# A change to a kernel

A Trainium2 kernel in raw Bass. Each change is traced through the code before it is run; then its result is given, and at the end why.

## The inputs

From the reference program:

~~~python
D_MODEL = 1024
BATCH = 1
SEQ = 256
DEPTH = 2
N_MIXERS = 2
N_SSD_LAYERS = (DEPTH + 1) // 2
N_HGRN_LAYERS = DEPTH // 2
NORM_EPS = 1e-6
SSD_EXPAND = 2
SSD_D_INNER = SSD_EXPAND * D_MODEL
SSD_HEAD_DIM = 64
SSD_N_HEADS = SSD_D_INNER // SSD_HEAD_DIM
SSD_N_GROUPS = 4
SSD_HEADS_PER_GROUP = SSD_N_HEADS // SSD_N_GROUPS
SSD_D_STATE = 128
SSD_CONV_WIDTH = 4
SSD_CONV_DIM = SSD_D_INNER + 2 * SSD_N_GROUPS * SSD_D_STATE
SSD_IN_DIM = SSD_D_INNER + SSD_CONV_DIM + SSD_N_HEADS
SSD_NORM_GROUP = SSD_D_INNER // SSD_N_GROUPS
SSD_CHUNK = 128
HGRN_EXPAND = 128
HGRN_N_HEADS = D_MODEL // HGRN_EXPAND
HGRN_K_DIM = HGRN_EXPAND
HGRN_V_DIM = D_MODEL // HGRN_N_HEADS
HGRN_FORGET_DIM = HGRN_N_HEADS * HGRN_K_DIM
HGRN_IN_DIM = 2 * HGRN_FORGET_DIM + 2 * D_MODEL
HGRN_CHUNK = 64
PEER_N_KEYS = 128
PEER_N_EXPERTS = PEER_N_KEYS * PEER_N_KEYS
PEER_N_HEADS = 8
PEER_D_QUERY = 256
PEER_D_HALF = PEER_D_QUERY // 2
PEER_TOPK = 16
PEER_TOKEN_BLOCK = 128
~~~

The reference program's inputs, by name, type and shape:

~~~text
x: float32 [1, 256, 1024]
mix_norm_g: float32 [2, 1024]
ffn_norm_g: float32 [2, 1024]
final_norm_g: float32 [1024]
ssd_w_in: float32 [1, 1024, 5152]
ssd_conv_w: float32 [1, 4, 3072]
ssd_conv_b: float32 [1, 3072]
ssd_dt_bias: float32 [1, 32]
ssd_a_log: float32 [1, 32]
ssd_d_skip: float32 [1, 32]
ssd_norm_g: float32 [1, 2048]
ssd_w_out: float32 [1, 2048, 1024]
hgrn_w_in: float32 [1, 1024, 4096]
hgrn_lb_logits: float32 [2, 1024]
hgrn_norm_g: float32 [1, 128]
hgrn_w_out: float32 [1, 1024, 1024]
peer_w_query: float32 [2, 1024, 2048]
peer_sub_keys: float32 [2, 8, 2, 128, 128]
peer_u: float32 [2, 16384, 1024]
peer_v: float32 [2, 16384, 1024]
~~~

## The kernel

This version passes the check below. Parts that the changes do not touch are left out, as marked.

~~~python
from contextlib import ExitStack
import concourse.bass as bass
from concourse import mybir
F32 = mybir.dt.float32
F32R = mybir.dt.float32r
U32 = mybir.dt.uint32
ALU = mybir.AluOpType
ACT = mybir.ActivationFunctionType
AX = mybir.AxisListType
P = 128
D = 1024
KC = D // P
T = 256
NB = T // P
TILE = KC * P
EPS = 1e-6
SSD_TILES = 40
CONV = 24
XT = 16
HEADS = 32
GROUPS = 4
HGRN_HEADS = 8
HCHUNK = 64
PH = 8
KEYS = 128
TOPK = 16
RAW = 4
SPL = 4
BANKS = 4
STREAM = [("ssd_in", SSD_TILES), ("ssd_out", 16), ("q0", 16), ("u0", 128), ("v0", 128),
          ("hgrn_in", 32), ("hgrn_out", 8), ("q1", 16), ("u1", 128), ("v1", 128)]
FIRST, POOL_LO, DVE_LO = {}, {}, {}
EVAC = {}
# ... lines 34 to 42 left out
COUNT = dict(STREAM)
STAGES = [n for n, _ in STREAM]
PAR = {}
# ... lines 46 to 50 left out
NPAR = _at
LEVELS = [1, 2, 4, 8, 16, 32, 64]
CON = {"ident": 0, "iota": 1, "tri": 2, "lev": 3}
NCON = 3 + len(LEVELS)
IN_STREAM = 3
ACTS = {"ssd_in": 1, "y0": 2, "y1": 3, "q0": 4, "hgrn_in": 5, "hgrn_out": 6, "q1": 7}
SCRATCH0 = 72
def trunk(nc, x_t, par, con, w_dt, weights, sub_keys, out_t):
    ctx = ExitStack()
    def sb(name, shape, dt=F32):
        return ctx.enter_context(nc.sbuf_tensor(name, shape, dt))
    def sem(name):
        return ctx.enter_context(nc.semaphore(name))
    with ctx:
# ... lines 65 to 74 left out
        ones = sb("ones", [P, P])
# ... lines 76 to 81 left out
        var = sb("var", [P, T])
# ... lines 83 to 87 left out
        bank = [ctx.enter_context(nc.psum_tensor(f"bank{i}", [P, 512], F32)) for i in range(8)]
        flat = big[:, :, :].rearrange("p a b -> p (a b)")
        def work(at, n, m=1):
            v = flat[:, at:at + n]
            return v if m == 1 else v.rearrange("p (m n) -> p m n", m=m)
        def par_at(name, i=0, rows=P):
            a = PAR[name][0] + i
            return pars[0:rows, a:a + 1]
        def acc(m):
            return bank[4 + m // 2][:, (m % 2) * T:(m % 2 + 1) * T]
        raw_in = [sem(f"raw_in{r}") for r in range(RAW)]
        hi_done = sem("hi_done")
        lo_pool = sem("lo_pool")
        lo_dve = sem("lo_dve")
        mm_done = sem("mm_done")
        evac = sem("evac")
        x_in = sem("x_in")
        par_in = sem("par_in")
        tri_in = sem("tri_in")
        lev_in = sem("lev_in")
        keys_in = sem("keys_in")
        stored = sem("stored")
        ones_set = sem("ones_set")
        sq_done = sem("sq_done")
        ms_done = sem("ms_done")
        var_done = sem("var_done")
        sd_done = sem("sd_done")
        hn_done = sem("hn_done")
        hhi_done = sem("hhi_done")
        hlo_done = sem("hlo_done")
        x_done = sem("x_done")
        own = sem("own")
        pads = sem("pads")
        conv_step = sem("conv_step")
        conv_act = sem("conv_act")
# ... lines 123 to 185 left out
        sq = work(0, 2048, KC)
        hn = work(2048, 2048, KC)
        zs = work(0, 4096, XT)
        xc = work(4096, 6144, CONV)
        pad = work(10240, CONV * (T + 3), CONV)
# ... lines 191 to 236 left out
        def level_bank(n, b):
            return bank[4 * (n % 2 if n > IN_STREAM else 1) + b]
        lst = small
        def rounds(eng, name, body, first=True, last=False):
            n = COUNT[name] // RAW
            a, b = int(first), n - int(last)
            if first:
                body(0)
            if b > a:
                with eng.Fori(a, b) as i:
                    body(i)
            if last:
                body(n - 1)
        block = ctx.enter_context(nc.Block())
        @block.sync
        def _(sp):
            sp.dma_start(pars[:, :], par).then_inc(par_in, 16)
            sp.dma_start(x[:, :, :], x_t).then_inc(x_in, 16)
            sp.dma_start(ident[:, :], con[CON["ident"]]).then_inc(par_in, 16)
            sp.dma_start(iota[:, :], con[CON["iota"]]).then_inc(par_in, 16)
            sp.dma_start(wdt[:, :, :], w_dt).then_inc(par_in, 16)
            sp.dma_start(tri, con[CON["tri"]]).then_inc(tri_in, 16)
            def load(name, i, r, before):
                if before is not None:
                    lo, count = before
                    sp.wait_ge(lo, count)
                sp.dma_start(raw[:, r, :, :], weights[name][RAW * i + r]
                             .rearrange("p (k c) -> p k c", k=KC)).then_inc(raw_in[r], 16)
            prev = None
            for name in STAGES:
                v = name[0] == "v"
                lo, at = (lo_dve, DVE_LO) if v else (lo_pool, POOL_LO)
                if name in ("q0", "q1"):
                    sp.wait_ge(hlo_done, 2 * ACTS["y1" if name == "q0" else "hgrn_out"])
                    sp.dma_start(sk, sub_keys[int(name[1])]).then_inc(keys_in, 16)
                def body(i):
                    for r in range(RAW):
                        if isinstance(i, int) and i == 0:
                            before = None
                            if prev is not None:
                                plo, pat = (lo_dve, DVE_LO) if prev[0] == "v" else (lo_pool, POOL_LO)
                                before = plo, pat[prev] + COUNT[prev] - RAW + r + 1
                        else:
                            before = lo, at[name] + RAW * i + r - RAW + 1
                        load(name, i, r, before)
                if name == "hgrn_in":
                    body(0)
                    sp.wait_ge(x_done, 2)
                    sp.dma_start(lev, con[CON["lev"]:NCON].rearrange("n p q -> p n q")).then_inc(lev_in, 16)
                    with sp.Fori(1, COUNT[name] // RAW) as i:
                        body(i)
                else:
                    rounds(sp, name, body)
                prev = name
            for e in range(2):
                ks = slice(4 * e, 4 * e + 4)
                sp.wait_ge(hn_done, 9 + e)
                sp.dma_start(out_t[:, ks, :], hn[:, ks, :]).then_inc(stored, 16)
            sp.wait_ge(stored, 32)
        @block.gpsimd
        def _(pool):
            nc.gpsimd.memset(pad[:, :, 0:3], 0.0).then_inc(pads, 1)
            def lo(name, i, r):
                g = FIRST[name] + RAW * i + r
                pool.wait_ge(hi_done, g + 1)
                nc.gpsimd.tensor_tensor(wlo[:, r, :, :], raw[:, r, :, :], whi[:, r, :, :].bitcast(F32),
                                        ALU.subtract).then_inc(lo_pool, 1)
            def los(name, a=0):
                with pool.Fori(a, COUNT[name] // RAW) as i:
                    for r in range(RAW):
                        lo(name, i, r)
            for layer in range(2):
                if layer == 0:
                    los("ssd_in")
                    los("ssd_out")
                else:
                    for r in range(RAW):
                        lo("hgrn_in", 0, r)
                    pool.wait_ge(x_done, 2)
                    nc.gpsimd.memset(reset, 1.0).then_inc(hset, 1)
                    nc.gpsimd.memset(att, 0.0).then_inc(hset, 1)
                    pool.wait_ge(hset, 2)
                    nc.gpsimd.memset(reset.rearrange("p h (c l) -> p (h c) l", l=HCHUNK)[:, :, 0:1],
                                     0.0).then_inc(hset, 1)
                    los("hgrn_in", 1)
                    los("hgrn_out")
                los(f"q{layer}")
                los(f"u{layer}")
                pool.wait_ge(lt_v, layer + 1)
                def differences(i):
                    for q in range(4):
                        if not (isinstance(i, int) and i == 0 and layer == 0):
                            pool.wait_ge(ohb_done, 64 * layer + 4 * i + q - 3)
                        n = 4 * i + q
                        nc.gpsimd.tensor_tensor(
                            dif[q], iota[:, :].unsqueeze(1).to_broadcast([P, 5, P]),
                            fives[:, bass.ds(n, 1), :].rearrange("p a b -> p (a b)").unsqueeze(2)
                            .to_broadcast([P, 5, P]), ALU.subtract).then_inc(dif_done, 1)
                differences(0)
                with pool.Fori(1, 16) as i:
                    differences(i)
                name = f"v{layer}"
                def c_lo(i):
                    for r in range(RAW):
                        j = RAW * i + r
                        pool.wait_ge(chi, 128 * layer + j + 1)
                        nc.gpsimd.tensor_tensor(hlo[:, r, :], big[:, bass.ds(j, 1), :].rearrange("p a b -> p (a b)"),
                                                hhi[:, r, :].bitcast(F32), ALU.subtract).then_inc(clo, 1)
                with pool.Fori(0, 32) as i:
                    c_lo(i)
        @block.scalar
        def _(act):
            def hi(g, r):
                act.wait_ge(raw_in[r], 16 * (g // RAW + 1) if isinstance(g, int) else 4 * (g - r) + 16)
                if not isinstance(g, int) or g >= SPL:
                    act.wait_ge(mm_done, g - SPL + 1)
                nc.scalar.activation(whi[:, r, :, :], raw[:, r, :, :], ACT.Copy).then_inc(hi_done, 1)
            def stream(name, out, a=0, b=None, last=False):
                def body(i, end=False):
                    for r in range(RAW):
                        g = FIRST[name] + RAW * i + r
                        if not end or r < 2:
                            hi(g + 2, (r + 2) % RAW)
                        out(RAW * i + r, r, g)
                b = COUNT[name] // RAW if b is None else b
                if a == 0 and name == "ssd_in" or b - a == 1:
                    body(a)
                    a += 1
                if b - int(last) > a:
                    with act.Fori(a, b - int(last)) as i:
                        body(i)
                if last:
                    body(b - 1, end=True)
            def copy_to(dst):
                def out(t, r, g):
                    act.wait_ge(mm_done, g + 1)
                    nc.scalar.activation(dst(t), bank[r][:, 0:T], ACT.Copy).then_inc(evac, 1)
                return out
            def col(t):
                return big[:, bass.ds(t, 1), :].rearrange("p a b -> p (a b)")
            def norm(n, ready, value):
                nc.scalar.preload_act_table(ACT.Sqrt)
                act.wait_ge(ready, value)
                nc.scalar.activation(sq, x[:, :, :], ACT.Square).then_inc(sq_done, 1)
                act.wait_ge(var_done, n + 1)
                nc.scalar.activation(rstd[:, :], var[:, :], ACT.Sqrt).then_inc(sd_done, 1)
            def acts_hi(src, ready, *values):
                for e in range(2):
                    act.wait_ge(ready, values[e])
                    nc.scalar.activation(hhi[:, 4 * e:4 * e + 4, :], src[:, 4 * e:4 * e + 4, :],
                                         ACT.Copy).then_inc(hhi_done, 1)
            hi(0, 0)
            hi(1, 1)
            norm(0, x_in, 16)
            acts_hi(hn, hn_done, 1, 2)
            act.wait_ge(par_in, 64)
            act.wait_ge(dt_v, 1)
            nc.scalar.activation(small[0:HEADS, 1, :], small[0:HEADS, 1, :], ACT.Exp).then_inc(dt_a, 1)
            nc.scalar.activation(aexp[:, :], par_at("a_log", 0, HEADS), ACT.Exp).then_inc(dt_a, 1)
            act.wait_ge(lb_v, 1)
            nc.scalar.activation(lbt[:, 0:2, :], lbt[:, 0:2, :], ACT.Exp).then_inc(lb_a, 1)
            act.wait_ge(dt_v, 2)
            nc.scalar.activation(small[0:HEADS, 3, :], small[0:HEADS, 2, :], ACT.Ln).then_inc(dt_a, 1)
            act.wait_ge(dt_v, 3)
            nc.scalar.activation(small[0:HEADS, 3, 0:P], small[0:HEADS, 3, 0:P], ACT.Exp).then_inc(dt_a, 1)
            nc.scalar.preload_act_table(ACT.Silu)
            def to_pad(t):
                return pad[:, bass.ds(t, 1), 3:T + 3].rearrange("p a b -> p (a b)")
            def conv_silu(i):
                act.wait_ge(conv_step, 16 * i + 16)
                v = xc[:, bass.ds(4 * i, 4), :]
                nc.scalar.activation(v, v, ACT.Silu).then_inc(conv_act, 1)
            stream("ssd_in", copy_to(to_pad), 0, CONV // RAW)
            for q in range(CONV // 4 - 2):
                conv_silu(q)
            stream("ssd_in", copy_to(lambda t: col(t - CONV)), CONV // RAW)
            for q in range(CONV // 4 - 2, CONV // 4):
                conv_silu(q)
            act.wait_ge(evac, SSD_TILES)
            nc.scalar.activation(zs, zs, ACT.Silu).then_inc(z_act, 1)
            for q in range(HEADS // 2):
                act.wait_ge(seg_v, q + 1)
# ... lines 419 to 426 left out
            for g in range(GROUPS):
                nc.scalar.activation(state[:, g, :], bank[4 + g][:, :], ACT.Copy).then_inc(st_a, 1)
            nc.scalar.preload_act_table(ACT.Sqrt)
            def y_square(g):
                act.wait_ge(y_v, g + 1)
                nc.scalar.activation(ysquare[g], xc[:, 4 * g:4 * g + 4, :], ACT.Square).then_inc(ysq, 1)
            def y_root(e):
                act.wait_ge(yvar, e + 1)
                v = yvars[:, 2 * e:2 * e + 2, :]
                nc.scalar.activation(v, v, ACT.Sqrt).then_inc(ysd, 1)
            def out_hi(i):
                for r in range(RAW):
                    hi(FIRST["ssd_out"] + RAW * i + r + 2, (r + 2) % RAW)
            for g in range(3):
                y_square(g)
            y_root(0)
            acts_hi(xc[:, 0:KC, :], yn, 1, 2)
            y_square(3)
            out_hi(0)
            y_root(1)
            out_hi(1)
            act.wait_ge(mm_done, FIRST["ssd_out"] + KC)
            acts_hi(xc[:, KC:XT, :], yn, 3, 4)
            with act.Fori(2, 4) as i:
                out_hi(i)
            for layer in range(2):
                if layer == 1:
                    norm(2, x_done, 2)
                    acts_hi(hn, hn_done, 5, 6)
                    def level(n):
                        act.wait_ge(lev_v, n + 1)
                        nc.scalar.activation(ebuf[n % 2], ebuf[n % 2], ACT.Exp).then_inc(lev_a, 1)
                    nc.scalar.preload_act_table(ACT.Sigmoid)
                    stream("hgrn_in", copy_to(col), 0, 3)
                    act.wait_ge(evac, EVAC["hgrn_in"] + KC)
                    nc.scalar.activation(sig, fr, ACT.Sigmoid).then_inc(hg_a, 1)
                    nc.scalar.activation(kr, fr, ACT.Sigmoid, scale=-1.0).then_inc(hg_a, 1)
                    stream("hgrn_in", copy_to(col), 3, 4)
                    nc.scalar.preload_act_table_set("natural_log_exp_and_others")
                    act.wait_ge(hg_v, 1)
# ... lines 467 to 475 left out
                    for n in range(IN_STREAM, len(LEVELS) + 1):
                        level(n)
                    act.wait_ge(evac, EVAC["hgrn_out"])
                    nc.scalar.activation(gr, gr, ACT.Silu).then_inc(hg_a, 1)
                    nc.scalar.preload_act_table(ACT.Sqrt)
                    act.wait_ge(lev_mm, len(LEVELS) + 2)
# ... lines 482 to 486 left out
                    for b in range(4):
                        act.wait_ge(o_mm, b + 1)
                        nc.scalar.activation(osquare[:, 2 * b:2 * b + 2, :],
                                             bank[b][:, :].rearrange("p (h l) -> p h l", h=2),
                                             ACT.Square).then_inc(osq, 1)
                    act.wait_ge(ovar, 1)
                    nc.scalar.activation(oroot, oroot, ACT.Sqrt).then_inc(osd, 1)
                    acts_hi(on_t, on, 2, 4)
                    with act.Fori(0, 2) as i:
                        for r in range(RAW):
                            hi(FIRST["hgrn_out"] + RAW * i + r + 2, (r + 2) % RAW)
                if layer == 0:
                    norm(1, x_done, 1)
                else:
                    norm(3, evac, EVAC["q1"])
                acts_hi(hn, hn_done, 4 * layer + 3, 4 * layer + 4)
                stream(f"q{layer}", copy_to(lambda t: col(t + SCRATCH0)))
                for n in range(2 * 4):
                    act.wait_ge(sc_mm, 8 * layer + n + 1)
                    b, m = divmod(n, 4)
                    nc.scalar.activation(sc[:, b, 4 * m:4 * m + 4, :],
                                         bank[4 + n % 4][:, :].rearrange("p (m k) -> p m k", m=4),
                                         ACT.Copy).then_inc(sc_a, 1)
                nc.scalar.preload_act_table(ACT.Gelu)
                def gelu(t, r, g):
                    act.wait_ge(mm_done, g + 1)
                    nc.scalar.activation(col(t), bank[r][:, 0:T], ACT.Gelu).then_inc(evac, 1)
                stream(f"u{layer}", gelu, 0, SCRATCH0 // RAW)
                act.wait_ge(lists, 2 * layer + 2)
                stream(f"u{layer}", gelu, SCRATCH0 // RAW)
                nc.scalar.activation(lst[:, 2, :], lst[:, 2, :], ACT.Exp).then_inc(gexp, 1)
                def square(n, q):
                    act.wait_ge(dif_done, n + 1)
                    v = dif[q]
                    nc.scalar.activation(v, v.bitcast(F32), ACT.Square).then_inc(dif_sq, 1)
                def one_hots(i, last=False):
                    first = isinstance(i, int) and i == 0 and layer == 0
                    for q in range(4):
# ... lines 525 to 534 left out
                        nc.scalar.activation(oha[:, q % 2, 3, :], v[:, 4, :].bitcast(F32), ACT.Relu,
                                             bias=picks[:, 1, bass.ds(16 * i + 4 * q + 3, 1)],
                                             scale=neg_gate[:, bass.ds(4 * i + q, 1)]).then_inc(ohb_done, 1)
                square(64 * layer, 0)
                one_hots(0)
# ... lines 540 to 542 left out
                def c_hi(j, r):
                    nc.scalar.activation(hhi[:, r, :], col(j), ACT.Copy).then_inc(chi, 1)
# ... lines 545 to 548 left out
                def v_round(i, end=False):
                    for r in range(RAW):
                        g = FIRST[name] + RAW * i + r
                        last = layer == 1
                        if not (end and r >= 2 and last):
                            hi(g + 2, (r + 2) % RAW)
                        if not (end and r >= 2):
                            act.wait_ge(mm_done, g + 2 - RAW + 1)
                            c_hi(RAW * i + r + 2, (r + 2) % RAW)
                with act.Fori(0, COUNT[name] // RAW - 1) as i:
                    v_round(i)
                v_round(COUNT[name] // RAW - 1, end=True)
            norm(4, x_done, 3)
        @block.tensor
        def _(pe):
            def split(out, r, start, stop, **kw):
                n = 0
                for k in range(KC):
                    for w, h in ((whi, hhi), (whi, hlo), (wlo, hhi)):
                        ins = nc.tensor.matmul(out, w[:, r, k, :], h[:, k, :], start=start and n == 0,
                                               stop=stop and n == 3 * KC - 1, **kw)
                        n += 1
                return ins
            def tile_ready(name, i, r):
                g = FIRST[name] + RAW * i + r
                pe.wait_ge(hi_done, g + 1)
                if name[0] == "v":
                    pe.wait_ge(lo_dve, DVE_LO[name] + RAW * i + r + 1)
                else:
                    pe.wait_ge(lo_pool, POOL_LO[name] + RAW * i + r + 1)
            def project(name, a=0, b=None):
                def body(i):
                    for r in range(RAW):
                        tile_ready(name, i, r)
                        e = EVAC[name] + RAW * i + r
                        if not isinstance(e, int) or e >= BANKS:
                            pe.wait_ge(evac, e - BANKS + 1)
                        split(bank[r][:, 0:T], r, True, True).then_inc(mm_done, 1)
                b = COUNT[name] // RAW if b is None else b
                if EVAC[name] == 0 or b - a == 1:
                    body(a)
                    a += 1
                if b > a:
                    with pe.Fori(a, b) as i:
                        body(i)
            def clear():
                for b in range(4, 8):
                    nc.tensor.matmul(bank[b][:, :], zero[:, 0:P], zero[:, :], start=True, stop=True,
                                     skip_group_check=True)
            def acts(name):
                pe.wait_ge(hhi_done, 2 * ACTS[name])
                pe.wait_ge(hlo_done, 2 * ACTS[name])
            def norm(n):
                pe.wait_ge(sq_done, n + 1)
                for k in range(KC):
                    ins = nc.tensor.matmul(bank[7][:, 0:T], ones[:, :], sq[:, k, :], start=k == 0,
                                           stop=k == KC - 1)
                ins.then_inc(ms_done, 1)
            pe.wait_ge(ones_set, 2)
            norm(0)
            pe.wait_ge(hn_done, 2)
            pe.wait_ge(par_in, 64)
            for k in range(KC):
                ins = nc.tensor.matmul(bank[4][0:HEADS, 0:T], wdt[:, k, :], hn[:, k, :], start=k == 0,
                                       stop=k == KC - 1)
            ins.then_inc(dt_mm, 1)
            acts("ssd_in")
            project("ssd_in")
            pe.wait_ge(dt_v, 4)
            idn = ident[0:HEADS, 0:HEADS]
            for n, (slot, c) in enumerate([(6, 0), (6, 1), (7, 0), (7, 1), (3, 0)]):
                ins = nc.tensor.transpose(bank[4][:, T + HEADS * n:T + HEADS * (n + 1)],
                                          small[0:HEADS, slot, c * P:(c + 1) * P], idn)
            ins.then_inc(tok_mm, 1)
            pe.wait_ge(conv_act, CONV // 4)
            pe.wait_ge(evac, SSD_TILES)
            for n in range(8):
                c, q = divmod(n, 4)
# ... lines 627 to 664 left out
            def y_tiles(a, b):
                for n in range(a, b):
                    if n % 2 == 0:
                        pe.wait_ge(dec_v, 3 * (n // 2) + 3)
                    for e in range(2):
                        m = 2 * n + e
                        for hh in range(2):
                            h = 2 * m + hh
                            rows = slice(64 * hh, 64 * hh + 64)
                            for c in range(NB):
                                out = bank[n][rows, e * T + c * P:e * T + (c + 1) * P]
                                ins = nc.tensor.matmul(out, xdt[:, c, 64 * h:64 * h + 64], decay[:, c, h, :],
                                                       start=True, stop=c == 0)
                                if c == 1:
                                    hg = 64 * (h % 8)
                                    ins = nc.tensor.matmul(out, state[:, h // 8, hg:hg + 64], cexp[:, h, :],
                                                           start=False, stop=True)
                    ins.then_inc(y_mm, 1)
            def y_means(e):
                for g in range(2 * e, 2 * e + 2):
                    pe.wait_ge(ysq, g + 1)
                    for m in range(4):
                        ins = nc.tensor.matmul(bank[e][:, (g % 2) * T:(g % 2 + 1) * T], ones[:, :],
                                               ysquare[g][:, m, :], start=m == 0, stop=m == 3)
                ins.then_inc(yms, 1)
            def accumulate(i):
                for r in range(RAW):
                    m = RAW * (i % 2) + r
                    tile_ready("ssd_out", i, r)
                    split(acc(m), r, False, True, skip_group_check=True).then_inc(mm_done, 1)
            y_tiles(0, 6)
            y_means(0)
            y_tiles(6, 8)
            pe.wait_ge(y_v, 4)
            clear()
            acts("y0")
            accumulate(0)
            y_means(1)
            accumulate(1)
            acts("y1")
            accumulate(2)
            accumulate(3)
            for layer in range(2):
                if layer == 1:
                    norm(2)
                    acts("hgrn_in")
                    def level(n):
                        if n == 0:
                            pe.wait_ge(hg_v, 3)
                            kk, qq = kr, qr
                        else:
                            pe.wait_ge(lev_q, n)
                            kk = qq = ebuf[(n - 1) % 2]
                        if 1 <= n <= IN_STREAM:
                            pe.wait_ge(att_v, 4 * n)
                        elif n > IN_STREAM + 1:
                            pe.wait_ge(att_v, 4 * (n - 1))
                        for b in range(4):
                            if n == len(LEVELS) + 1 and b >= 2:
                                break
                            for m in range(4):
                                if n <= len(LEVELS):
                                    h, blk = divmod(4 * b + m, 2)
                                    ks = qs = slice(blk * P, (blk + 1) * P)
                                else:
                                    h, ks, qs = 4 * b + m, slice(0, P), slice(P, T)
                                ins = nc.tensor.matmul(level_bank(n, b)[:, P * m:P * (m + 1)],
                                                       kk[:, h, ks], qq[:, h, qs], start=True, stop=True)
                        ins.then_inc(lev_mm, 1)
                    project("hgrn_in", 0, 5)
                    for n in range(IN_STREAM):
                        level(n)
                        project("hgrn_in", 5 + n, 6 + n)
                    pe.wait_ge(evac, EVAC["hgrn_out"])
                    for n in range(4):
                        b, part = divmod(n, 2)
# ... lines 741 to 779 left out
                pe.wait_ge(keys_in, 16 * layer + 16)
                pe.wait_ge(evac, EVAC[f"u{layer}"])
                for n in range(8):
                    if n >= 4:
# ... lines 784 to 798 left out
                ins.then_inc(lt_mm, 1)
                pe.wait_ge(evac, EVAC[f"u{layer}"] + 128)
                def gates(i):
                    for q in range(4):
                        n = 64 * layer + 4 * i + q
                        pe.wait_ge(oha_done, n + 1)
                        pe.wait_ge(ohb_done, n + 1)
                        if not (isinstance(i, int) and i == 0 and layer == 0):
                            pe.wait_ge(gated, n - 3)
                        for t in range(4):
                            ins = nc.tensor.matmul(bank[q][:, P * t:P * (t + 1)], oha[:, q % 2, t, :],
                                                   ohb[q][:, t, :].bitcast(F32), start=True, stop=True)
                        ins.then_inc(gate_mm, 1)
# ... lines 812 to 817 left out
                def contract(i):
                    for r in range(RAW):
                        tile_ready(name, i, r)
                        pe.wait_ge(chi, 128 * layer + RAW * i + r + 1)
                        pe.wait_ge(clo, 128 * layer + RAW * i + r + 1)
                        for m in range(KC):
                            for w, h in ((whi, hhi), (whi, hlo), (wlo, hhi)):
                                ins = nc.tensor.matmul(acc(m), w[:, r, m, :], h[:, r, :], start=False,
                                                       stop=True, skip_group_check=True)
                        ins.then_inc(mm_done, 1)
                with pe.Fori(0, 32) as i:
                    contract(i)
            norm(4)
        @block.vector
        def _(dve):
            count = [0]
            def step(ins):
                count[0] += 1
                ins.then_inc(own, 1)
                dve.wait_ge(own, count[0])
            def norm(n, split=True):
                dve.wait_ge(ms_done, n + 1)
                nc.vector.tensor_scalar(var[:, :], bank[7][:, 0:T], EPS, None, ALU.add).then_inc(var_done, 1)
                dve.wait_ge(sd_done, n + 1)
                step(nc.vector.reciprocal(rstd[:, :], rstd[:, :]))
                for k in range(KC):
                    ins = nc.vector.scalar_tensor_tensor(out=hn[:, k, :], in0=x[:, k, :],
                                                         scalar=par_at("norm_g", n * KC + k),
                                                         in1=rstd[:, :], op0=ALU.mult, op1=ALU.mult)
                    if k % 4 == 3:
                        ins.then_inc(hn_done, 1)
            def acts_lo(src, value):
                for e in range(2):
                    ks = slice(4 * e, 4 * e + 4)
                    dve.wait_ge(hhi_done, 2 * value - 1 + e)
                    nc.vector.tensor_tensor(hlo[:, ks, :], src[:, ks, :], hhi[:, ks, :].bitcast(F32),
                                            ALU.subtract).then_inc(hlo_done, 1)
            def add_acc(value):
                dve.wait_ge(mm_done, value)
                for b in range(4):
                    v = x[:, 2 * b:2 * b + 2, :]
                    ins = nc.vector.tensor_tensor(v, v, bank[4 + b][:, :].rearrange("p (m t) -> p m t", m=2),
                                                  ALU.add)
                ins.then_inc(x_done, 1)
            nc.vector.memset(ones[:, :], 1.0 / D).then_inc(ones_set, 1)
            nc.vector.memset(zero[:, :], 0.0).then_inc(ones_set, 1)
            step(nc.vector.memset(mean[:, :], 0.0))
            at = HGRN_HEADS - 1
            nc.vector.memset(mean[:, at:at + 1], 1.0 / P).then_inc(ones_set, 1)
            dve.wait_ge(par_in, 64)
            a = PAR["lb"][0]
            lg = pars[:, a:a + 2 * KC].rearrange("p (l k) -> p l k", l=2)
            step(nc.vector.tensor_tensor(lbt[:, 2, :], lg[:, 0, :], lg[:, 1, :], ALU.max))
            nc.vector.tensor_tensor(lbt[:, 0:2, :], lg, lbt[:, 2:3, :].to_broadcast([P, 2, KC]),
                                    ALU.subtract).then_inc(lb_v, 1)
            norm(0)
            dve.wait_ge(dt_mm, 1)
            sm = lambda i: small[0:HEADS, i, :]
            v, u, w, t3, d, z, dt, acs = (sm(i) for i in range(8))
            step(nc.vector.tensor_scalar(v, bank[4][0:HEADS, 0:T], par_at("dt_bias", 0, HEADS), None, ALU.add))
            step(nc.vector.tensor_scalar(u, v, -1.0, None, ALU.mult))
            nc.vector.tensor_tensor(u, u, v, ALU.min).then_inc(dt_v, 1)
            acts_lo(hn, ACTS["ssd_in"])
            dve.wait_ge(dt_a, 2)
            nc.vector.tensor_scalar(w, u, 1.0, None, ALU.add).then_inc(dt_v, 1)
            dve.wait_ge(dt_v, 2)
            step(nc.vector.tensor_scalar(d, w, -1.0, None, ALU.add))
            step(nc.vector.tensor_scalar(z, d, 0.0, None, ALU.is_equal))
            step(nc.vector.tensor_tensor(d, d, z, ALU.add))
            step(nc.vector.reciprocal(d, d))
            step(nc.vector.tensor_tensor(z, z, u, ALU.mult))
            dve.wait_ge(dt_a, 3)
            step(nc.vector.tensor_tensor(t3, t3, u, ALU.mult))
            step(nc.vector.tensor_tensor(t3, t3, d, ALU.mult))
            step(nc.vector.tensor_tensor(t3, t3, z, ALU.add))
            step(nc.vector.scalar_tensor_tensor(out=dt, in0=v, scalar=0.0, in1=t3, op0=ALU.max, op1=ALU.add))
            step(nc.vector.tensor_scalar(d, dt, aexp[:, :], -1.0, ALU.mult, ALU.mult))
            step(nc.vector.memset(z, 1.0))
            step(nc.vector.memset(z.rearrange("p (c l) -> p c l", l=P)[:, :, 0:1], 0.0))
            step(nc.vector.tensor_tensor_scan(acs, z, d, 0.0, ALU.mult, ALU.add))
            nc.vector.tensor_scalar(t3[:, 0:P], acs[:, 0:P], -1.0, acs[:, P - 1:P], ALU.mult,
                                    ALU.add).then_inc(dt_v, 1)
            dve.wait_ge(dt_a, 4)
            nc.vector.tensor_tensor(t3[:, 0:P], t3[:, 0:P], dt[:, 0:P], ALU.mult).then_inc(dt_v, 1)
# ... lines 902 to 910 left out
            for i in range(CONV // 4):
                dve.wait_ge(evac, 4 * i + 4)
                for tap in range(4):
                    if tap:
                        dve.wait_ge(conv_step, 16 * i + 4 * tap)
                    for m in range(4 * i, 4 * i + 4):
                        src = pad[:, m, 3 - tap:3 - tap + T]
# ... lines 918 to 921 left out
                        else:
                            ins = nc.vector.scalar_tensor_tensor(out=xc[:, m, :], in0=src, scalar=cw,
                                                                 in1=xc[:, m, :], op0=ALU.mult, op1=ALU.add)
                        ins.then_inc(conv_step, 1)
            dve.wait_ge(tok_mm, 1)
            nc.vector.tensor_copy(tok5, bank[4][:, T:T + 5 * HEADS].rearrange("p (n h) -> p n h", n=5)) \
# ... lines 928 to 983 left out
            def y_vars(e):
                dve.wait_ge(yms, e + 1)
                nc.vector.tensor_scalar(yvars[:, 2 * e:2 * e + 2, :], bank[e][:, :].rearrange("p (g t) -> p g t", g=2),
                                        float(D) / 512, EPS, ALU.mult, ALU.add).then_inc(yvar, 1)
            def y_norm(e):
                dve.wait_ge(ysd, e + 1)
                v = yvars[:, 2 * e:2 * e + 2, :]
                step(nc.vector.reciprocal(v, v))
                for m in range(KC * e, KC * e + KC):
                    ins = nc.vector.scalar_tensor_tensor(out=xc[:, m, :], in0=xc[:, m, :],
                                                         scalar=par_at("ssd_g", m), in1=yvars[:, m // 4, :],
                                                         op0=ALU.mult, op1=ALU.mult)
                    if m % 4 == 3:
                        ins.then_inc(yn, 1)
# ... lines 998 to 1006 left out
            for layer in range(2):
                if layer == 1:
# ... lines 1009 to 1021 left out
                    nc.vector.tensor_tensor_scan(bc.rearrange("p h l -> p (h l)"),
                                                 reset.rearrange("p h l -> p (h l)"),
                                                 fr.rearrange("p h l -> p (h l)"), 0.0,
                                                 ALU.mult, ALU.add).then_inc(hg_v, 1)
                    dve.wait_ge(hg_v, 3)
                    dve.wait_ge(lev_in, 16)
                    def halves(v, m):
                        w = v.rearrange("p h l -> p (h l)").rearrange("p (n l) -> p n l", l=2 * m)
                        return w[:, :, 0:m], w[:, :, m:2 * m]
# ... lines 1031 to 1057 left out
                    def factors(n):
                        dve.wait_ge(lev_a, n + 1)
                        m = LEVELS[n] if n < len(LEVELS) else P
                        (el, eu), (kl, _), (_, qu) = (halves(v, m) for v in (ebuf[n % 2], kr, qr))
                        nc.vector.tensor_tensor(eu, eu, qu, ALU.mult)
                        nc.vector.tensor_tensor(el, el, kl, ALU.mult).then_inc(lev_q, 1)
                    def merge(n):
                        mask = ident[:, :] if n == 0 else lev[:, n - 1, :]
                        dve.wait_ge(lev_mm, n + 1)
                        if n:
                            dve.wait_ge(att_v, 4 * n)
                        for b in range(4):
                            nc.vector.copy_predicated(
                                att[:, 4 * b:4 * b + 4, :],
                                mask.bitcast(U32).unsqueeze(1).to_broadcast([P, 4, P]),
                                level_bank(n, b)[:, :].rearrange("p (m l) -> p m l", m=4)) \
                                .then_inc(att_v, 1)
# ... lines 1075 to 1088 left out
                    dve.wait_ge(oms, 1)
                    nc.vector.tensor_scalar(oroot, bank[4][0:HGRN_HEADS, 0:T], EPS, None, ALU.add).then_inc(ovar, 1)
                    dve.wait_ge(osd, 1)
                    nc.vector.reciprocal(oroot, oroot).then_inc(orec, 1)
# ... lines 1093 to 1098 left out
                    for m in range(KC):
                        dve.wait_ge(mm_done, FIRST["hgrn_out"] + m + 1)
                        nc.vector.tensor_tensor(x[:, m, :], x[:, m, :], bank[m % BANKS][:, 0:T],
                                                ALU.add).then_inc(evac, 1)
                    dve.wait_ge(evac, EVAC["q1"])
                norm(1 + 2 * layer)
                acts_lo(hn, ACTS[f"q{layer}"])
                tc = [0]
                def own_step(ins, before=[0]):
                    tc[0] += 1
                    ins.then_inc(tk, 1)
                def settle():
                    dve.wait_ge(tk, tk_base + tc[0])
                tk_base = layer * TK_STEPS
                def top16(values, indices, src, spare):
                    n = range(len(src))
                    for i in n:
# ... lines 1116 to 1181 left out
                def multiply(grp, b):
                    dve.wait_ge(gate_mm, 64 * layer + grp + 1)
                    v = big[:, :, bass.ds(4 * grp, 4)]
                    nc.vector.tensor_tensor(v, v, bank[b][:, :].rearrange("p (n j) -> p j n", n=4),
                                            ALU.mult).then_inc(gated, 1)
                def gates(i):
                    first = isinstance(i, int) and i == 0
                    for q in range(4):
# ... lines 1190 to 1197 left out
                        if not (first and q == 0):
                            multiply(4 * i + q - 1, (q + 3) % 4)
                dve.wait_ge(evac, EVAC[f"u{layer}"] + 128)
                gates(0)
                with dve.Fori(1, 16) as i:
# ... lines 1203 to 1212 left out
TK_STEPS = NB * (PH * (2 * 5 + 1 + 5) + 4 + 2 * 3 + 1)
def kernel(**inputs):
# ... lines 1215 to 1218 left out
    def tiles(w):
        k, n = w.shape
        v = w.reshape(k // D, KC, P, n // P, P).transpose(3, 0, 2, 1, 4)
        return v.reshape(n // P, k // D, P, TILE)
    def column(v):
        return v.reshape(-1, P).T
    def rows(v):
        return np.concatenate([v, np.zeros(P - v.shape[0], v.dtype)])[:, None]
# ... lines 1227 to 1229 left out
        "ssd_in": tiles(np.concatenate([w_in[:, d_in:d_in + n_conv], w_in[:, :d_in]], axis=1))[:, 0],
# ... lines 1231 to 1262 left out
    ap = {k: nc.dram_tensor(k, v.shape, F32, kind="ExternalInput").ap() for k, v in arrays.items()}
    out = nc.dram_tensor("out_t", (P, KC, T), F32, kind="ExternalOutput").ap()
# ... lines 1265 to 1270 left out
~~~

## The check

Each version is built for the chip and then run in the instruction-level simulator with its race detector on. The run must end, and the outputs must be finite and agree with the reference within bounds. A version can fail by a data race, a semaphore race, a deadlock, NaN or inf, wrong values, a read of memory that it has not written, or a refusal by the build. The simulator fills memory that was never written with NaN and refuses most reads of bytes that still belong to an earlier tile.

## Change 1, to the kernel above

~~~diff
--- before.py
+++ after.py
@@ -250,8 +250,8 @@
         block = ctx.enter_context(nc.Block())
         @block.sync
         def _(sp):
+            sp.dma_start(x[:, :, :], x_t).then_inc(x_in, 16)
             sp.dma_start(pars[:, :], par).then_inc(par_in, 16)
-            sp.dma_start(x[:, :, :], x_t).then_inc(x_in, 16)
             sp.dma_start(ident[:, :], con[CON["ident"]]).then_inc(par_in, 16)
             sp.dma_start(iota[:, :], con[CON["iota"]]).then_inc(par_in, 16)
             sp.dma_start(wdt[:, :, :], w_dt).then_inc(par_in, 16)
@@ -281,7 +281,7 @@
                         load(name, i, r, before)
                 if name == "hgrn_in":
                     body(0)
-                    sp.wait_ge(x_done, 2)
+                    sp.wait_ge(x_done, 8)
                     sp.dma_start(lev, con[CON["lev"]:NCON].rearrange("n p q -> p n q")).then_inc(lev_in, 16)
                     with sp.Fori(1, COUNT[name] // RAW) as i:
                         body(i)
@@ -312,7 +312,7 @@
                 else:
                     for r in range(RAW):
                         lo("hgrn_in", 0, r)
-                    pool.wait_ge(x_done, 2)
+                    pool.wait_ge(x_done, 8)
                     nc.gpsimd.memset(reset, 1.0).then_inc(hset, 1)
                     nc.gpsimd.memset(att, 0.0).then_inc(hset, 1)
                     pool.wait_ge(hset, 2)
@@ -374,10 +374,11 @@
                 return out
             def col(t):
                 return big[:, bass.ds(t, 1), :].rearrange("p a b -> p (a b)")
-            def norm(n, ready, value):
-                nc.scalar.preload_act_table(ACT.Sqrt)
-                act.wait_ge(ready, value)
-                nc.scalar.activation(sq, x[:, :, :], ACT.Square).then_inc(sq_done, 1)
+            def norm(n, ready, values):
+                for b in range(4):
+                    act.wait_ge(ready, values[b])
+                    nc.scalar.activation(sq[:, 2 * b:2 * b + 2, :], x[:, 2 * b:2 * b + 2, :],
+                                         ACT.Square).then_inc(sq_done, 1)
                 act.wait_ge(var_done, n + 1)
                 nc.scalar.activation(rstd[:, :], var[:, :], ACT.Sqrt).then_inc(sd_done, 1)
             def acts_hi(src, ready, *values):
@@ -385,28 +386,33 @@
                     act.wait_ge(ready, values[e])
                     nc.scalar.activation(hhi[:, 4 * e:4 * e + 4, :], src[:, 4 * e:4 * e + 4, :],
                                          ACT.Copy).then_inc(hhi_done, 1)
+            nc.scalar.preload_act_table(ACT.Sqrt)
             hi(0, 0)
             hi(1, 1)
-            norm(0, x_in, 16)
+            norm(0, x_in, [16] * 4)
             acts_hi(hn, hn_done, 1, 2)
+            def to_pad(t):
+                return pad[:, bass.ds(t, 1), 3:T + 3].rearrange("p a b -> p (a b)")
+            def conv_silu(i):
+                act.wait_ge(conv_step, 16 * i + 16)
+                v = xc[:, bass.ds(4 * i, 4), :]
+                nc.scalar.activation(v, v, ACT.Silu).then_inc(conv_act, 1)
+            stream("ssd_in", copy_to(to_pad), 0, 1)
+            nc.scalar.preload_act_table_set("natural_log_exp_and_others")
             act.wait_ge(par_in, 64)
             act.wait_ge(dt_v, 1)
             nc.scalar.activation(small[0:HEADS, 1, :], small[0:HEADS, 1, :], ACT.Exp).then_inc(dt_a, 1)
             nc.scalar.activation(aexp[:, :], par_at("a_log", 0, HEADS), ACT.Exp).then_inc(dt_a, 1)
             act.wait_ge(lb_v, 1)
             nc.scalar.activation(lbt[:, 0:2, :], lbt[:, 0:2, :], ACT.Exp).then_inc(lb_a, 1)
+            stream("ssd_in", copy_to(to_pad), 1, 2)
             act.wait_ge(dt_v, 2)
             nc.scalar.activation(small[0:HEADS, 3, :], small[0:HEADS, 2, :], ACT.Ln).then_inc(dt_a, 1)
+            stream("ssd_in", copy_to(to_pad), 2, 3)
             act.wait_ge(dt_v, 3)
             nc.scalar.activation(small[0:HEADS, 3, 0:P], small[0:HEADS, 3, 0:P], ACT.Exp).then_inc(dt_a, 1)
             nc.scalar.preload_act_table(ACT.Silu)
-            def to_pad(t):
-                return pad[:, bass.ds(t, 1), 3:T + 3].rearrange("p a b -> p (a b)")
-            def conv_silu(i):
-                act.wait_ge(conv_step, 16 * i + 16)
-                v = xc[:, bass.ds(4 * i, 4), :]
-                nc.scalar.activation(v, v, ACT.Silu).then_inc(conv_act, 1)
-            stream("ssd_in", copy_to(to_pad), 0, CONV // RAW)
+            stream("ssd_in", copy_to(to_pad), 3, CONV // RAW)
             for q in range(CONV // 4 - 2):
                 conv_silu(q)
             stream("ssd_in", copy_to(lambda t: col(t - CONV)), CONV // RAW)
@@ -434,16 +440,17 @@
                 act.wait_ge(yvar, e + 1)
                 v = yvars[:, 2 * e:2 * e + 2, :]
                 nc.scalar.activation(v, v, ACT.Sqrt).then_inc(ysd, 1)
-            def out_hi(i):
-                for r in range(RAW):
+            def out_hi(i, rs=range(RAW)):
+                for r in rs:
                     hi(FIRST["ssd_out"] + RAW * i + r + 2, (r + 2) % RAW)
             for g in range(3):
                 y_square(g)
             y_root(0)
             acts_hi(xc[:, 0:KC, :], yn, 1, 2)
             y_square(3)
-            out_hi(0)
+            out_hi(0, range(2))
             y_root(1)
+            out_hi(0, range(2, RAW))
             out_hi(1)
             act.wait_ge(mm_done, FIRST["ssd_out"] + KC)
             acts_hi(xc[:, KC:XT, :], yn, 3, 4)
@@ -451,7 +458,8 @@
                 out_hi(i)
             for layer in range(2):
                 if layer == 1:
-                    norm(2, x_done, 2)
+                    nc.scalar.preload_act_table(ACT.Sqrt)
+                    norm(2, x_done, range(5, 9))
                     acts_hi(hn, hn_done, 5, 6)
                     def level(n):
                         act.wait_ge(lev_v, n + 1)
@@ -495,10 +503,11 @@
                     with act.Fori(0, 2) as i:
                         for r in range(RAW):
                             hi(FIRST["hgrn_out"] + RAW * i + r + 2, (r + 2) % RAW)
+                nc.scalar.preload_act_table(ACT.Sqrt)
                 if layer == 0:
-                    norm(1, x_done, 1)
+                    norm(1, x_done, range(1, 5))
                 else:
-                    norm(3, evac, EVAC["q1"])
+                    norm(3, evac, [EVAC["q1"] - KC + 2 * b + 2 for b in range(4)])
                 acts_hi(hn, hn_done, 4 * layer + 3, 4 * layer + 4)
                 stream(f"q{layer}", copy_to(lambda t: col(t + SCRATCH0)))
                 for n in range(2 * 4):
@@ -558,7 +567,8 @@
                 with act.Fori(0, COUNT[name] // RAW - 1) as i:
                     v_round(i)
                 v_round(COUNT[name] // RAW - 1, end=True)
-            norm(4, x_done, 3)
+            nc.scalar.preload_act_table(ACT.Sqrt)
+            norm(4, x_done, range(9, 13))
         @block.tensor
         def _(pe):
             def split(out, r, start, stop, **kw):
@@ -585,7 +595,7 @@
                             pe.wait_ge(evac, e - BANKS + 1)
                         split(bank[r][:, 0:T], r, True, True).then_inc(mm_done, 1)
                 b = COUNT[name] // RAW if b is None else b
-                if EVAC[name] == 0 or b - a == 1:
+                if EVAC[name] + a == 0 or b - a == 1:
                     body(a)
                     a += 1
                 if b > a:
@@ -599,21 +609,23 @@
                 pe.wait_ge(hhi_done, 2 * ACTS[name])
                 pe.wait_ge(hlo_done, 2 * ACTS[name])
             def norm(n):
-                pe.wait_ge(sq_done, n + 1)
                 for k in range(KC):
+                    if k % 2 == 0:
+                        pe.wait_ge(sq_done, 4 * n + k // 2 + 1)
                     ins = nc.tensor.matmul(bank[7][:, 0:T], ones[:, :], sq[:, k, :], start=k == 0,
                                            stop=k == KC - 1)
                 ins.then_inc(ms_done, 1)
             pe.wait_ge(ones_set, 2)
             norm(0)
+            acts("ssd_in")
+            project("ssd_in", 0, 1)
             pe.wait_ge(hn_done, 2)
             pe.wait_ge(par_in, 64)
             for k in range(KC):
                 ins = nc.tensor.matmul(bank[4][0:HEADS, 0:T], wdt[:, k, :], hn[:, k, :], start=k == 0,
                                        stop=k == KC - 1)
             ins.then_inc(dt_mm, 1)
-            acts("ssd_in")
-            project("ssd_in")
+            project("ssd_in", 1)
             pe.wait_ge(dt_v, 4)
             idn = ident[0:HEADS, 0:HEADS]
             for n, (slot, c) in enumerate([(6, 0), (6, 1), (7, 0), (7, 1), (3, 0)]):
@@ -687,8 +699,8 @@
                         ins = nc.tensor.matmul(bank[e][:, (g % 2) * T:(g % 2 + 1) * T], ones[:, :],
                                                ysquare[g][:, m, :], start=m == 0, stop=m == 3)
                 ins.then_inc(yms, 1)
-            def accumulate(i):
-                for r in range(RAW):
+            def accumulate(i, rs=range(RAW)):
+                for r in rs:
                     m = RAW * (i % 2) + r
                     tile_ready("ssd_out", i, r)
                     split(acc(m), r, False, True, skip_group_check=True).then_inc(mm_done, 1)
@@ -698,8 +710,9 @@
             pe.wait_ge(y_v, 4)
             clear()
             acts("y0")
-            accumulate(0)
+            accumulate(0, range(1))
             y_means(1)
+            accumulate(0, range(1, RAW))
             accumulate(1)
             acts("y1")
             accumulate(2)
@@ -856,9 +869,8 @@
                 dve.wait_ge(mm_done, value)
                 for b in range(4):
                     v = x[:, 2 * b:2 * b + 2, :]
-                    ins = nc.vector.tensor_tensor(v, v, bank[4 + b][:, :].rearrange("p (m t) -> p m t", m=2),
-                                                  ALU.add)
-                ins.then_inc(x_done, 1)
+                    nc.vector.tensor_tensor(v, v, bank[4 + b][:, :].rearrange("p (m t) -> p m t", m=2),
+                                            ALU.add).then_inc(x_done, 1)
             nc.vector.memset(ones[:, :], 1.0 / D).then_inc(ones_set, 1)
             nc.vector.memset(zero[:, :], 0.0).then_inc(ones_set, 1)
             step(nc.vector.memset(mean[:, :], 0.0))
@@ -871,13 +883,13 @@
             nc.vector.tensor_tensor(lbt[:, 0:2, :], lg, lbt[:, 2:3, :].to_broadcast([P, 2, KC]),
                                     ALU.subtract).then_inc(lb_v, 1)
             norm(0)
+            acts_lo(hn, ACTS["ssd_in"])
             dve.wait_ge(dt_mm, 1)
             sm = lambda i: small[0:HEADS, i, :]
             v, u, w, t3, d, z, dt, acs = (sm(i) for i in range(8))
             step(nc.vector.tensor_scalar(v, bank[4][0:HEADS, 0:T], par_at("dt_bias", 0, HEADS), None, ALU.add))
             step(nc.vector.tensor_scalar(u, v, -1.0, None, ALU.mult))
             nc.vector.tensor_tensor(u, u, v, ALU.min).then_inc(dt_v, 1)
-            acts_lo(hn, ACTS["ssd_in"])
             dve.wait_ge(dt_a, 2)
             nc.vector.tensor_scalar(w, u, 1.0, None, ALU.add).then_inc(dt_v, 1)
             dve.wait_ge(dt_v, 2)
~~~

### Trace

1. The hunks, in diff order.
 - SP: the `x_t` load (`x_in`) moves ahead of `pars` (`par_in`). Two `x_done` waits, on SP and Pool, go from 2 to 8.
 - ACT `norm`: one Square becomes four over chunk pairs of `sq`/`x`, each incrementing `sq_done`; the Sqrt preload moves to the callers.
 - ACT start: `ssd_in` streaming is cut into rounds 0, 1, 2 and 3..5, with the dt Exp/Ln work in between and a named table set.
 - ACT `out_hi(0)` is split around `y_root(1)`. Norms 1, 2, 3 and 4 get value lists.
 - PE `project`: the peel test becomes `EVAC[name] + a == 0`. PE `norm` waits on `sq_done` per pair. Round 0 of `ssd_in` goes before the dt matmul (bank 4). `accumulate(0)` is split around `y_means(1)` (bank 1).
 - DVE `add_acc`: an `x_done` increment per bank 4..7. `acts_lo` moves before the dt work.

2. SP reorder. `x_in` has its own semaphore and one DMA. `par_in` still collects pars, ident, iota and wdt, so 64 means all four have landed. No wait rests on a partial `par_in` value in the printed lines. Closed by `act.wait_ge(par_in, 64)` and its PE and DVE twins.

3. `x_done` counts. `add_acc` now adds 4 per call: 1..4, 5..8, 9..12. SP and Pool waited for the second call's end, formerly 2, now 8. ACT uses `range(1, 5)`, `range(5, 9)` and `range(9, 13)`. The numbers agree, and DVE is the only printed incrementer.

4. Start-up: can the new order deadlock? PE runs norm(0), then `acts("ssd_in")` needs `hhi_done` 2 and `hlo_done` 2. ACT supplies the first in `acts_hi`. DVE supplies the second in `acts_lo`, which now precedes `dve.wait_ge(dt_mm, 1)`; left in its old place it would have closed a cycle.
 PE round 0 has e = 0..3, so it takes no evac wait. ACT round 0 issues hi(2), hi(3), hi(4) (`mm_done` 1) and hi(5) (`mm_done` 2), with outs waiting for `mm_done` 1..4. PE then does the dt matmul, `dt_mm` rises, DVE gives `dt_v` 1, and ACT goes on. No cycle appears.

5. PE `project("ssd_in", 1)`: `EVAC` is 0 and a is 1, so the peel is skipped and `Fori(1, 10)` runs. Trip i = 1, r = 0 waits for evac 4 - 4 + 1 = 1, which ACT round 0 gives. ACT rounds 1 and 2 are single bodies with int g; round 3 starts a Fori(3, 6). There r = 2 loads g = 4i + 4 into slot 0 and waits for `4*(g - 0) + 16`: at i = 3 that is 80 = 16 * (16/4 + 1). It matches.

6. Does moving the dt matmul after the first projection let anything overwrite `hn`? `hn` is flat 2048..4096 and `pad` starts at 10240, `xc` at 4096. The first overwrite of 2048..4096 is by the `zs` copies (tiles 24 and up), each after an `mm_done` that PE raises behind the dt matmul. The Trainium skill's TensorE page says matmuls complete in program order. `acts_lo` reads `hn` before that too, by `hlo_done`. Closed.

7. The ssd_out split. ACT: hi(42) and hi(43) wait for `mm_done` 39 and 40, then `y_root(1)` needs `yvar` 2, which needs `yms` 2. PE reaches `y_means(1)` after tile 40 alone, whose `hi_done` 41 was met during streaming. `y_square(3)` is issued before. Afterwards hi(44) waits for `mm_done` 41, already raised. Bank 1 is apart from acc banks 4..7. No deadlock.

8. Norm 3: the values are EVAC["q1"] - 6, -4, -2 and 0, and the DVE loop over m raises evac once per chunk of `x`. Pair b needs chunks 2b and 2b+1, so 2b + 2 increments. Those adds read `bank[m % BANKS]`, banks 0..3; PE norm writes bank 7. Separate banks.

9. Norms 1, 2 and 4 follow `add_acc`. Does bank 7 stay safe there? The DVE code is, for b in 0..3, `nc.vector.tensor_tensor(v, v, bank[4 + b]...` with `.then_inc(x_done, 1)`. For b = 3 it reads bank 7, both halves, holding acc(6) and acc(7).
 PE norm writes `bank[7][:, 0:T]` with `start=k == 0`.
 Before the change, PE waited for `sq_done` n + 1. That Square waited for the single `x_done` that came from the last add, so the bank 7 read had finished.
 After it, at k = 0 PE waits for `sq_done` 4n + 1. For n = 2 that is 9, raised by the first Square, which waited for `x_done` 5. `x_done` 5 comes from the b = 0 add alone, reading bank 4. The b = 3 add comes three adds later.

10. Could another wait on PE order it? For norm(2), the printed PE lines go from `contract`'s Fori straight into the layer 1 branch, `norm(2)`, with no wait on `x_done`. For norm(4), `norm(4)` follows the loop directly too. DVE waits only for PE's `mm_done` before the adds, which orders the old contract writes before the read, not the read before the new norm write. The PE waits at k = 2, 4 and 6 need `sq_done` 10..12, still after the k = 0 write; only k = 6 would have come behind the b = 3 add.
 So PE's k = 0 write (and k = 1, 2, 3, 4, 5) to bank 7 is unordered with DVE's read of bank 7.

11. Is overlap likely too? ACT's Square of 512 elements costs roughly 0.6 µs, while DVE's adds for b = 1 and 2 with a PSUM operand run at 1x, over 1 µs together. PE can write bank 7 before or during the b = 3 read, spoiling acc(6) in `x`. The Trainium skill's PSUM page says a TensorE write and VectorE read in one bank and quadrant at once is a collision, and asks for semaphore guards by bank.
 The first instance may be norm(1), after ssd_out; PE's lines 741 to 779 are left out, so norm(2) is the certain printed one.

12. Other parts of the square split: `sq` chunks land at flat 0..2048 after all contract matmuls (DVE waits for `mm_done` first), and DVE's later adds write other chunks of `x`. No conflict. Lines left out in gates, one_hots, top16, y_tiles, exponents and kernel are not guessed at.

13. Weighing: the start-up reorder, counts and splits hold up. The per-pair handshake removed the only edge protecting bank 7, between the b = 3 `add_acc` read and the PE norm's first write. The detector should report this unordered PSUM access before any output comparison. Wrong values would be the consequence, ranked behind it.

Verdict before the run: it fails with a data race (chance of passing: 4 in 100).

### Result

The version failed with a data race.

~~~text
PsumBankConflict: PSUM bank conflict (core 0): PE WRITE(bank7) and the earlier DVE READ(bank7) both use PSUM bank 7, partitions 0-31, and nothing orders them: the earlier instruction is DVE instruction #279 and engine PE is only synchronized with DVE instructions through #276.
Prior Instruction I-6038 : DVE TensorTensor out=[dt.float32@x_set+1536:[[2048, 128], [1, 512]]] in=[dt.float32@x_set+1536:[[2048, 128], [1, 512]], dt.float32@bank7_set:[[512, 128], [1, 512]]] op=AluOpType.add  update:S[x_done]++1
Current Instruction I-3679 :  PE Matmult wait:S[sq_done]>=5 out=[dt.float32@bank7_set:[[512, 128], [1, 256]]] in=[dt.float32@big_set:[[32768, 128], [1, 256]], dt.float32@ones_set:[[128, 128], [1, 128]]] start_tensor_calc=True stop_tensor_calc=False tile_size=(128, 128) tile_position=(0, 0) 
~~~

## Trying a fix

Step 9's fault at norm(1): `sq_done` 5 is its first Square; DVE #279 is the b = 3 add, while PE is synchronized only through #276, the b = 0 add. That add reads bank 4, so placing the norm sum there orders its first write and keeps the pairwise handshake.

~~~diff
--- before.py
+++ after.py
@@ -613,5 +613,5 @@
                     if k % 2 == 0:
                         pe.wait_ge(sq_done, 4 * n + k // 2 + 1)
-                    ins = nc.tensor.matmul(bank[7][:, 0:T], ones[:, :], sq[:, k, :], start=k == 0,
+                    ins = nc.tensor.matmul(bank[4][:, 0:T], ones[:, :], sq[:, k, :], start=k == 0,
                                            stop=k == KC - 1)
                 ins.then_inc(ms_done, 1)
@@ -851,5 +851,5 @@
             def norm(n, split=True):
                 dve.wait_ge(ms_done, n + 1)
-                nc.vector.tensor_scalar(var[:, :], bank[7][:, 0:T], EPS, None, ALU.add).then_inc(var_done, 1)
+                nc.vector.tensor_scalar(var[:, :], bank[4][:, 0:T], EPS, None, ALU.add).then_inc(var_done, 1)
                 dve.wait_ge(sd_done, n + 1)
                 step(nc.vector.reciprocal(rstd[:, :], rstd[:, :]))
~~~

At norms 1, 2 and 4 the first Square follows the only add that reads bank 4; later adds read banks 5 to 7. After norm(0), the dt matmul reuses bank 4 behind `hn_done` 2, hence behind DVE's read. Norm 3 follows the `oroot` read in DVE order. The remaining risk is a left-out use of bank 4 or a second fault hidden in the reordered start-up; both seem small. Chance of passing: 87 in 100.

The patched version passed the check.

The passing run confirms that bank 4 gives the norm sum enough order at every call; the patched version was not run on a chip. The patch cures the fault: the first matmul now follows the add that reads its bank, with no wait added. It gives up no reorder, split or overlap of the change. Another place to mend is PE's `norm`, by a wait for the last `x_done` of each `add_acc`, at the cost of the early matmuls.

## Why change 1 failed

The case turns on the rule that accesses of two engines to one PSUM bank, in the same 32 partitions, must be ordered. Here DVE's earlier read had to be ordered before PE's write. The message applies the rule, and the Trainium skill's PSUM page asks for semaphore guards by bank and quadrant, or simply by bank. In the passing kernel, one increment on the last add, then one Square over all of `x`, gave that order. A chip is exposed too: an early matmul can overwrite acc(6) before it is added, and an overlap raises `PSUM_COLLISION`.

The trace in hindsight. Step 9 decided it, with the right bank, the right add and the lost edge; step 10 found no other wait for norm 2. Its arithmetic for n = 2 (9 and `x_done` 5) becomes 5 and 1 for the reported norm 1.

Step 6 holds for the `zs` copies as a group, which are tiles 24 and up. `col(t - CONV)` is 256 wide, so tiles 24..31 fill 0..2048 and the first of the copies to reach `hn` is tile 32.

Step 11 left norm 1 open because PE's call lies in left-out lines; the message settles that it is the first instance. The timing there is an estimate. The failing run stopped here and named no second fault. The patched version keeps every reorder and split of the change and passed the same check, which bears out the rest of step 13. Step 12 lists `y_tiles` among the parts with left-out lines: PE's body is printed in full, DVE's is left out.

To carry over. When one completion signal is split into per-piece signals, list every resource that the old signal protected besides the data pieces. Here the PSUM bank of the last add was reused by a consumer released after the first.
